# A change to a kernel

A Trainium2 kernel in raw Bass. Each change is traced through the code before it is run; then its result is given, and at the end why.

## The inputs

From the reference program:

~~~python
D_MODEL = 2048
BATCH = 1
SEQ = 256
DEPTH = 1
DEC_BATCH = 8
DEC_SEQ = 16
PAST_LEN = 128
CHUNK = 64
Q_BLOCK = 128
SPARSE_Q_BLOCK = CHUNK
MLA_HEADS = D_MODEL // 256
MLA_NOPE = 128
MLA_ROPE = 64
MLA_V = 128
KV_LORA = 512
DSA_HEADS = D_MODEL // 256
DSA_HEAD_DIM = 128
IDX_HEADS = 16
IDX_DIM = 64
TOPK_MAX = 256
N_BUCKETS = 32
MAX_DISTANCE = 128
ROPE_THETA = 10000.0
EPS = 1e-6
WIDTH_A = MLA_HEADS * MLA_V
WIDTH_B = DSA_HEADS * DSA_HEAD_DIM
MIX_WIDTH = WIDTH_A + WIDTH_B
IN_SPLITS = (MLA_HEADS * (MLA_NOPE + MLA_ROPE), KV_LORA, MLA_ROPE, WIDTH_A,
             WIDTH_B, WIDTH_B, WIDTH_B, IDX_HEADS * IDX_DIM, IDX_DIM, IDX_HEADS, WIDTH_B)
IN_WIDTH = sum(IN_SPLITS)
kernel_name = "hybrid_mla_dsa_streaming_step"
_drawn_inputs = setup_inputs
def setup_inputs(seed: int = 0) -> dict:
    key = jax.random.key(seed)
    ks = jax.random.split(key, 24)
    nrm = lambda k, shape, s=1.0: jax.random.normal(k, shape, jnp.float32) * s
    return {
        "x_prompt": nrm(ks[0], (BATCH, SEQ, D_MODEL)),
        "x_sample": nrm(ks[1], (DEC_BATCH, DEC_SEQ, D_MODEL)),
        "cache_mla_ckv": nrm(ks[2], (DEPTH, DEC_BATCH, PAST_LEN, KV_LORA)),
        "cache_mla_krope": nrm(ks[3], (DEPTH, DEC_BATCH, PAST_LEN, MLA_ROPE)),
        "cache_dsa_k": nrm(ks[4], (DEPTH, DEC_BATCH, PAST_LEN, DSA_HEADS, DSA_HEAD_DIM)),
        "cache_dsa_v": nrm(ks[5], (DEPTH, DEC_BATCH, PAST_LEN, DSA_HEADS, DSA_HEAD_DIM)),
        "cache_idx_k": nrm(ks[6], (DEPTH, DEC_BATCH, PAST_LEN, IDX_DIM)),
        "c_prompt": nrm(ks[7], (BATCH, D_MODEL)),
        "c_sample": nrm(ks[8], (DEC_BATCH, D_MODEL)),
        "w_ada": nrm(ks[9], (DEPTH, D_MODEL, 3 * D_MODEL), 0.5 * D_MODEL ** -0.5),
        "b_ada": nrm(ks[10], (DEPTH, 3 * D_MODEL), 0.02),
        "ln_gain": 1.0 + nrm(ks[11], (DEPTH, D_MODEL), 0.02),
        "w_in": nrm(ks[12], (DEPTH, D_MODEL, IN_WIDTH), D_MODEL ** -0.5),
        "mla_kv_gain": 1.0 + nrm(ks[13], (DEPTH, KV_LORA), 0.02),
        "w_uk": nrm(ks[14], (DEPTH, MLA_HEADS, MLA_NOPE, KV_LORA), KV_LORA ** -0.5),
        "w_uv": nrm(ks[15], (DEPTH, MLA_HEADS, MLA_V, KV_LORA), KV_LORA ** -0.5),
        "rel_bias": nrm(ks[16], (N_BUCKETS, DSA_HEADS), 0.5),
        "out_gain_a": 1.0 + nrm(ks[17], (DEPTH, WIDTH_A), 0.02),
        "out_gain_b": 1.0 + nrm(ks[18], (DEPTH, WIDTH_B), 0.02),
        "w_out": nrm(ks[19], (DEPTH, MIX_WIDTH, D_MODEL), MIX_WIDTH ** -0.5),
        "final_gain": 1.0 + nrm(ks[20], (D_MODEL,), 0.02),
    }
def setup_inputs(seed=0):
    import zlib
    import numpy as np
    out = dict(_drawn_inputs(seed))
    spreads = {}
    factors = {'mla_kv_gain': 7.98,
     'out_gain_a': 156.158,
     'out_gain_b': 162.162,
     'final_gain': 23.331,
     'cache_mla_ckv': 8.0,
     'cache_mla_krope': 8.0}
    for name, (base, spread) in spreads.items():
        noise = np.random.default_rng([zlib.crc32(name.encode()), seed]).standard_normal(out[name].shape)
        drawn = base * np.exp(spread * noise) if base else spread * noise
        out[name] = __import__('jax').numpy.asarray(drawn.astype(out[name].dtype))
    for name, factor in factors.items():
        out[name] = (out[name] * factor).astype(out[name].dtype)
    return out
~~~

## The kernel

This version passes the check below. Parts that the changes do not touch are left out, as marked.

~~~python
from contextlib import ExitStack
import numpy as np
import concourse.bass as bass
from concourse import mybir
F32 = mybir.dt.float32
F32R = mybir.dt.float32r
ALU = mybir.AluOpType
ACT = mybir.ActivationFunctionType
AX = mybir.AxisListType
P = 128
D = 2048
KT = D // P
NT = 3
TOK = NT * P
SEQ, DB, DS, PAST = 256, 8, 16, 128
HEADS, HD, ROPE, LORA = 8, 128, 64, 512
CB = LORA // P
IH, IE = 16, 64
NKEY = PAST + DS
CHUNK = 64
EPS = 1e-6
TOPK_P, TOPK_S = min(256, SEQ // 4), min(256, NKEY // 4)
# ... lines 23 to 26 left out
MLA_SCALE = float(HD + ROPE) ** -0.5
# ... lines 28 to 75 left out
UNITS = units()
# ... lines 77 to 79 left out
    out, before, ring = [], [], 0
# ... lines 81 to 91 left out
        before.append([sum(x.count(b) for x in out) for b in mine])
# ... lines 93 to 95 left out
STEP_BANKS = {
    "gains": "S", "bias": "O", "xT": "T", "uvT": "S", "modT": "S", "ckT": "T", "kiT": "S", "qrT": "T", "qrsT": "TO",
# ... lines 98 to 104 left out
def plan():
    rows = [[] for _ in UNITS]
    def put(u, *steps):
        rows[u] += steps
    def run(u, kind, n, stride=1):
        for i in range(n):
            rows[u + stride * i].append((kind, i))
# ... lines 112 to 141 left out
    run(u + 2, "qrT", 2)
    put(u + 4, ("qrsT", 0))
# ... lines 144 to 243 left out
    return rows
# ... lines 245 to 301 left out
def program(nc, i, o, ctx):
# ... lines 303 to 309 left out
    hT_hi = fixed("hT_hi", [P, KT, TOK], F32R)
    hT_lo = fixed("hT_lo", [P, KT, TOK], F32R)
# ... lines 312 to 325 left out
    modT = fixed("modT", [P, 2, KT, 9])
    gcol = fixed("gcol", [P, 32])
    hankel_s = fixed("hankel_s", [P, NKEY])
    wis = fixed("wis", [P, NT, IH])
    wcol = fixed("wcol", [P, DB, 2])
    stat = fixed("stat", [P, 64])
    ssq_y = fixed("ssq_y", [P, NT, 4])
    u0 = end
    def at(name, kib, shape, dt=F32):
        off = u0 + int(kib * 1024)
        assert off + 4 * int(np.prod(shape[1:])) <= 229344, name
        return nc.alloc_sbuf_tensor_at(name, shape, dt, offset=off)
    wuvT = at("wuvT", 0, [P, CB, HEADS * HD])
    x_sb = at("x_sb", 16, [P, NT, D])
    xsT = at("xsT", 40, [P, KT, TOK])
    modA = at("modA", 64, [P, 2 * D])
    c_rows = at("c_rows", 80, [P, 2, P])
    xdiag = at("xdiag", 82, [P, NT, P])
    cT = at("cT", 56, [P, 9, KT])
    gains_in = at("gains_in", 88, [P, P])
    relb = at("relb", 88.5, [P, HEADS])
    onehot = at("onehot", 89, [P, NDELTA])
    biasv = at("biasv", 91, [P, NDELTA])
    wuv = at("wuv", 24, [P, 2, LORA])
    kvg = at("kvg", 84, [P, LORA])
    ckvn = at("ckvn", 46, [P, NT, LORA])
    misc = at("misc", 68, [P, NT, 144])
    qrr = at("qrr", 52, [P, NT, HEADS, ROPE])
    rt = at("rt", 58, [P, 4, HEADS * 32])
    qro = at("qro", 62, [P, NT, HEADS, ROPE])
    krd = at("krd", 76, [P, NT, 2, ROPE])
    kid = at("kid", 77.5, [P, NT, 2, IE])
    sqx = at("sqx", 40, [P, 2, D // 2])
    sqj = at("sqj", 70, [P, LORA])
    qnT = at("qnT", 16, [P, HEADS, TOK])
# ... lines 361 to 367 stand in the diff
    wuk = at("wuk", 62, [P, 2, LORA])
    wukT = at("wukT", 66, [P, 2, CB, HD])
    probs = at("probs", 70, [P, 2, 3 * P])
    probsT = at("probsT", 73, [P, 2, 3 * P])
    stage = at("stage", 76, [P, NT, 512])
    o_aT = at("o_aT", 82, [P, HEADS, TOK])
    krc = at("krc", 68, [P, DB, ROPE])
    krcT = at("krcT", 28, [P, DB, NKEY])
    qlT = at("qlT", 46, [P, CB, DB, P])
    ckvc = at("ckvc", 16, [P, 4, LORA])
    cnew = at("cnew", 24, [P, 2, LORA])
    ckvcT = at("ckvcT", 62, [P, 2, CB, NKEY])
    wsel = at("wsel", 0, [P, DB, 2, P])
    kic = at("kic", 8, [P, DB, 2, IE])
    kicT = at("kicT", 28, [P, DB, NKEY])
    q_iT = at("q_iT", 16, [P, HEADS, SEQ])
    q_isT = at("q_isT", 24, [P, DB, HEADS, DS])
    idx = at("idx", 33, [P, NT, SEQ])
    work = at("work", 36, [P, NT, SEQ])
    nsel = at("nsel", 39, [P, NT, SEQ])
    mx8 = at("mx8", 42, [P, 8])
    rl = at("rl", 58, [P, 512])
    rls = at("rls", 60, [P, 2, NKEY])
    osq = at("osq", 62, [P, 2, TOK])
    ysum = at("ysum", 65, [P, TOK])
    rstd_y = at("rstd_y", 65, [P, TOK])
    gl = at("gl", 66.5, [P, GL, TOK])
    q_bT = at("q_bT", 46, [P, HEADS, TOK])
    kT = at("kT", 0, [P, HEADS, TOK])
    kload = at("kload", 62, [P, 2, HEADS * HD])
    hankel = at("hankel", 62, [P, HEADS, SEQ])
    vp = at("vp", 28, [P, 2, HEADS * HD])
    o_bT = at("o_bT", 16, [P, HEADS, TOK])
    kcT = at("kcT", 28, [P, HEADS, NKEY])
    vc = at("vc", 42, [P, HEADS * HD])
# ... lines 403 to 414 left out
    bank = {n: nc.alloc_psum_tensor(f"bank{n}", [P, 512], F32) for n in "STO"}
# ... lines 416 to 418 left out
    g_d = nc.dram_tensor("gate_scratch", [16, P, TOK], F32).ap()
    sems = {}
    def sem(name):
        if name not in sems:
            sems[name] = ctx.enter_context(nc.semaphore(name))
        return sems[name]
# ... lines 425 to 437 left out
    def unit_sources(kind, j, k0, k1):
        ks = slice(k0, k1)
# ... lines 440 to 449 left out
        c0, w = {"ckv": (CKV0, 512), "kb": (KB0, 512), "vb": (VB0, 512), "ga": (GA0, 256), "qi": (QI0, 256),
                 "gb": (GB0, 256), "qb": (QB0, 256)}[kind]
        return [(0, w, w_in[:, ks, c0 + j * w:c0 + (j + 1) * w])]
# ... lines 453 to 476 left out
        for b, before in zip(BANKS[c], BEFORE[c]):
# ... lines 478 to 486 left out
    def _(sp):
# ... lines 488 to 490 left out
        for u, (c, k) in enumerate(UNITS):
# ... lines 492 to 496 left out
            if kind in ("m0", "m1"):
                h0 = 4 * (kind == "m1")
                for n in range(per):
                    src = w_in[:, per * k + n, QA0 + 192 * h0:QA0 + 192 * (h0 + 4)]
                    sp.dma_start(dst[:, n, 0:256].rearrange("p (h e) -> p h e", e=ROPE),
# ... lines 502 to 504 left out
        for t in range(NT):
            rows = out_rows["y"][0][:, t] if t < 2 else out_rows["y"][1]
            for name, cols in (("y_lo", slice(0, D // 2)), ("y_hi", slice(D // 2, D))):
                sp.wait_ge(sem(name), t + 1)
                sp.dma_start(rows[:, cols], res[:, t, cols]).then_inc(sem("y_out"), 16)
        sp.wait_ge(sem("y_out"), 16 * 2 * NT)
    @block.gpsimd
    def _(pool):
# ... lines 513 to 533 left out
        def h(kt):
# ... lines 535 to 537 left out
            smp = xsT[:, kt, SEQ:TOK].rearrange("p (b t) -> p b t", t=DS)
# ... lines 539 to 550 left out
        def bias_rd(_):
            pool.wait_ge(sem("bias_out"), 16)
            for h in range(HEADS):
                load(hankel_s[DS * h:DS * (h + 1), :],
                     bass.AP(bias_d.tensor, h * NDELTA + P - DS, [[1, DS], [1, NKEY]]), "hankel_s_in")
        def ckn(_):
            pool.wait_ge(sem("ckvn_ready"), NT)
            load(out_rows["ckv"][0], ckvn[:, 0:2, :], "ckv_out")
            load(out_rows["ckv"][1], ckvn[:, 2, :], "ckv_out")
        def rk(_):
            pool.wait_ge(sem("rk_ready"), 1)
            load(out_rows["kr"][0], krd[:, 0:2, 0, :], "kr_out")
            load(out_rows["kr"][1], krd[:, 2, 0, :], "kr_out")
            load(out_rows["ki"][0], kid[:, 0:2, 0, :], "kr_out")
            load(out_rows["ki"][1], kid[:, 2, 0, :], "kr_out")
            load(wi_d, wis[:, 2, :], "wi_out")
            pool.wait_ge(sem("wi_out"), 16)
            for j in range(HEADS):
                load(wcol[DS * j:DS * (j + 1), :, :],
                     bass.AP(wi_d.tensor, 2 * j, [[IH, DS], [IH * DS, DB], [1, 2]]), "wcol_in")
        def ld_uv(h):
            if h == 0:
                filled(pool, "xT", 11)
                load(kvg[:], bass.AP(i["mla_kv_gain"].tensor, 0, [[0, P], [1, LORA]]), "kvg_in")
            if h >= 2:
                filled(pool, "uvT", h - 2)
            load(wuv[:, h % 2, :], i["w_uv"][0, h], f"wuv_in{h % 2}")
        def ld_uk(n):
            if n >= 2:
                m = n - 2
                filled(pool, *(("ukT", m) if m < HEADS else ("ql", m - HEADS)))
            if n == 0:
                filled(pool, "qrsT", 0)
            load(wuk[:, n % 2, :], i["w_uk"][0, n % HEADS], f"wuk_in{n % 2}")
        def ld_krc(_):
            filled(pool, "kn", HEADS - 1)
            load(krc[:], i["cache_mla_krope"][0].rearrange("b s e -> s b e"), "krc_in")
        def ld_ck(b):
            if b == 0:
                filled(pool, "ql", HEADS - 1)
                pool.wait_ge(sem("ckv_out"), 32)
            if b >= 4:
# ... lines 593 to 598 stand in the diff
        def ld_kic(_):
            filled(pool, "oa", 1)
            for n in range(2):
                load(kic[:, :, n, :], i["cache_idx_k"][0].rearrange("b s e -> s b e"), "kic_in")
            pool.memset(wsel[:], 0.0).then_inc(sem("wsel_zero"), 1)
        def ld_g(n):
            if n == 0:
                filled(pool, "oa", 1)
            if n >= GL:
                pool.wait_ge(sem("y_done"), n - GL + 1)
            if n == 8:
                filled(pool, "dt", HEADS - 1)
            stored(pool, "ga" if n < 8 else "gb", n // 2 % 4)
            load(gl[:, n % GL, :], g_d[n], f"gl_in{n % GL}")
        def ld_k(t):
            if t == 0:
                pool.wait_ge(sem("y_done"), 8)
                stored(pool, "kb", 1)
            if t >= 2:
                filled(pool, "kl", t - 2)
            load(kload[:, t % 2, :], out_rows["kb"][0][:, t] if t < 2 else out_rows["kb"][1], f"kload_in{t % 2}")
        def ld_hankel(_):
            filled(pool, "ks", DB - 1)
            load(hankel[:], bass.AP(bias_d.tensor, 0, [[1, P], [NDELTA, HEADS], [1, SEQ]]), "hankel_in")
        def ld_v(_):
            stored(pool, "vb", 1)
            filled(pool, "ds", DB - 1)
            filled(pool, "dsp", DB - 1)
            load(vp[:], out_rows["vb"][0], "vp_in")
        def ld_kc(b):
            n = NT + b
            filled(pool, *(("kl", n - 2) if n - 2 < NT else ("ks", n - 2 - NT)))
            load(kload[:, n % 2, :], i["cache_dsa_k"][0, b].rearrange("s h d -> s (h d)"), f"kload_in{n % 2}")
        def ld_vc(b):
            if b == 0:
# ... lines 634 to 657 left out
        for u, (c, k) in enumerate(UNITS):
            kind, j = CHUNKS[c][:2]
            if last_unit(u) and (kind, j) in staged_count:
                moved(pool, kind, j)
                if kind in ("kb", "vb"):
                    cols = slice(512 * j, 512 * (j + 1))
                    pool.dma_start(out_rows[kind][0][:, :, cols], stage[:, 0:2, :]).then_inc(staged_out, 16)
                    pool.dma_start(out_rows[kind][1][:, cols], stage[:, 2, :]).then_inc(staged_out, 16)
                else:
                    n = 2 * j + (8 if kind == "gb" else 0)
                    pool.dma_start(g_d[n:n + 2].rearrange("n p t -> p n t"),
                                   stage[:, 0:2, 0:TOK]).then_inc(staged_out, 16)
# ... lines 670 to 680 left out
    def _(act):
# ... lines 682 to 687 left out
        def copy(out, in_, scale=1.0, func=ACT.Copy, **kw):
            return nc.scalar.activation(out, in_, func, scale=scale, **kw)
        def split(u):
# ... lines 691 to 696 left out
            copy(w_hi[:, u % SPLIT, 0:w], raw[:, u % RAW, 0:w]).then_inc(hi_ready, 1)
        def evict(c, u):
# ... lines 699 to 710 left out
            for n, b in enumerate(BANKS[c]):
                src = ps[b]
                if kind == "ada":
                    dst = modA[0:18, 512 * j:512 * (j + 1)] if j < 8 else stage[0:18, 2, :]
                    ins = copy(dst, src[0:18, :])
                elif kind == "ckv":
                    ins = copy(ckvn[:, n, :], src[:])
                elif kind in ("m0", "m1"):
                    h0, c0, w = (0, 0, 64) if kind == "m0" else (4, 64, 80)
                    copy(qrr[:, n, h0:h0 + 4, :].rearrange("p h e -> p (h e)"), src[:, 0:256])
                    ins = copy(misc[:, n, c0:c0 + w], src[:, 256:256 + w])
                elif kind == "qn":
                    ins = copy(qnT[:, 2 * j + n, :], src[:, 0:TOK], scale=MLA_SCALE)
                elif kind == "qb":
                    ins = copy(q_bT[:, 2 * j + n, :], src[:, 0:TOK], scale=DSA_SCALE)
                elif kind == "qi":
                    copy(q_iT[:, 2 * j + n, :], src[:, 0:SEQ])
                    ins = copy(q_isT[:, :, 2 * j + n, :], src[:, SEQ:TOK].rearrange("p (b t) -> p b t", t=DS))
                else:
                    w = 512 if nb == NT else TOK
                    ins = copy(stage[:, n, 0:w], src[:, 0:w])
                ins.then_inc(proj_free[b], 1)
        def gains(n):
            filled(act, "gains", n, "S")
            copy(gcol[:], bank["S"][:, 0:32]).then_inc(free["S"], 1)
        def bias(n):
            filled(act, "bias", n, "O")
            copy(biasv[0:HEADS, :], bank["O"][0:HEADS, :]).then_inc(free["O"], 1)
        def xsq(t):
            act.wait_ge(sem("x_in"), 32)
            if t:
                act.wait_ge(sem("xsq"), t)
            nc.scalar.activation(sqx[:, 0, :], x_sb[:, t, 0:D // 2], ACT.Square,
                                 accum_out=stat[:, 2 * t:2 * t + 1]).then_inc(sem("xsq"), 1)
        def xr(_):
            act.wait_ge(sem("xms"), 1)
            nc.scalar.activation(stat[:, 12:15], stat[:, 8:11], ACT.Sqrt).then_inc(sem("xrms"), 1)
        def xT(n):
            filled(act, "xT", n, "T")
            t, g = n % NT, n // NT
            copy(xsT[:, 4 * g:4 * g + 4, P * t:P * (t + 1)],
                 bank["T"][:].rearrange("p (k q) -> p k q", q=P)).then_inc(free["T"], 1)
        def h(kt):
            act.wait_ge(sem("mod_ready"), kt // MQ + 1)
            link(nc.scalar.activation(xsT[:, kt, 0:SEQ], xsT[:, kt, 0:SEQ], ACT.Identity, scale=modT[:, 1, kt, 0:1],
                                      bias=modT[:, 0, kt, 0:1]))
            act.wait_ge(sem("h_ready"), kt + 1)
            copy(hT_hi[:, kt, :], xsT[:, kt, :]).then_inc(sem("hT_hi_ready"), 1)
        def ckn(_):
            moved(act, "ckv", 0)
            for t in range(NT):
                if t:
                    act.wait_ge(sem("csq"), t)
                nc.scalar.activation(sqj[:], ckvn[:, t, :], ACT.Square,
                                     accum_out=stat[:, 16 + t:17 + t]).then_inc(sem("csq"), 1)
            act.wait_ge(sem("cms"), 1)
            nc.scalar.activation(stat[:, 24:27], stat[:, 20:23], ACT.Sqrt).then_inc(sem("crms"), 1)
        def ckT(t):
            filled(act, "ckT", t, "T")
            copy(ckvT[:, :, P * t:P * (t + 1)],
# ... lines 771 to 777 stand in the diff
            copy(qrT[:, :, P * t:P * (t + 1)], bank["T"][:].rearrange("p (k q) -> p k q", q=P),
                 scale=MLA_SCALE).then_inc(free["T"], 1)
        def qrsT_(n):
            for g, b in enumerate("TO"):
                filled(act, "qrsT", n, b)
                for hh in range(4):
                    ins = copy(qrsT[0:ROPE, :, 4 * g + hh, :],
                               bank[b][0:ROPE, P * hh:P * (hh + 1)].rearrange("p (b t) -> p b t", t=DS),
                               scale=MLA_SCALE)
                ins.then_inc(free[b], 1)
        def vm_(n):
            filled(act, "vm", n, "O")
            copy(vm[:, n // 2, 512 * (n % 2):512 * (n % 2 + 1)], bank["O"][:]).then_inc(free["O"], 1)
        def expo(e, parts, src=None):
            for p0, w, s0 in parts:
                ins = nc.scalar.activation(probs[:, e, p0:p0 + w], probs[:, e, p0:p0 + w] if src is None else src,
                                           ACT.Exp, bias=stat[:, 32 + 2 * e + s0:33 + 2 * e + s0],
                                           accum_out=stat[:, 36 + 2 * e + s0:37 + 2 * e + s0])
            return ins
        def prompt_exp(h_, name):
            act.wait_ge(sem(name + "_max"), h_ + 1)
            expo(h_ % 2, [(0, P, 0), (P, 2 * P, 1)]).then_inc(sem(name + "_exp"), 1)
        def mp(h_):
            prompt_exp(h_, "mp")
        def dp(h_):
            prompt_exp(h_, "dp")
        def prompt_T(kind, h_):
            filled(act, kind, h_, "T")
            copy(probsT[:, h_ % 2, :], bank["T"][:, 0:3 * P]).then_inc(free["T"], 1)
        def mt(h_):
            prompt_T("mt", h_)
        def dt(h_):
            prompt_T("dt", h_)
        def krc_(n):
            filled(act, "krc", n, "T")
            copy(krcT[0:ROPE, 4 * n:4 * n + 4, 0:P],
                 bank["T"][0:ROPE, :].rearrange("p (b s) -> p b s", s=P)).then_inc(free["T"], 1)
        def st(b):
            filled(act, "st", b, "T")
            copy(ckvcT[:, b % 2, :, 0:P], bank["T"][:].rearrange("p (k s) -> p k s", s=P)).then_inc(free["T"], 1)
        def sample_exp(kind, b):
            act.wait_ge(sem(kind + "_max"), b + 1)
            e = b % 2
            expo(e, [(0, NKEY, 0)], bank["S"][:, 0:NKEY]).then_inc(free["S"], 1)
# ... lines 822 to 825 left out
        def sp(b):
            filled(act, "sp", b, "S")
            copy(probsT[:, b % 2, 0:P], bank["S"][:, P:2 * P])
            copy(probsT[0:DS, b % 2, P:2 * P], bank["S"][0:DS, 2 * P:3 * P]).then_inc(free["S"], 1)
        def dsp(b):
            filled(act, "dsp", b, "S")
            copy(probsT[:, b % 2, 0:P], bank["S"][:, P:2 * P])
            for n in range(2):
                ins = copy(pnew[n][:, :, DS * b:DS * (b + 1)],
# ... lines 835 to 846 left out
        def ysq(g):
            filled(act, "ysq", g)
            nc.scalar.activation(rstd_y[:], bank["O"][:, 0:TOK], ACT.Sqrt, scale=1.0 / (HEADS * HD),
# ... lines 850 to 853 left out
        def yh(n):
# ... lines 855 to 858 left out
            copy(hT_hi[:, n, :], src[:, n % 8, :]).then_inc(sem("hT_hi_ready"), 1)
        def kic_(n):
            filled(act, "kic", n, "T")
            copy(kicT[:, 4 * n:4 * n + 4, 0:P],
# ... lines 863 to 868 left out
        def is_(b):
# ... lines 870 to 872 left out
            nc.scalar.activation(rls[:].rearrange("p a s -> p (a s)"), bank["T"][:, 0:2 * NKEY],
                                 ACT.Relu).then_inc(free["T"], 1)
        def kl(t):
            filled(act, "kl", t, "T")
            copy(kT[:, 0:4, P * t:P * (t + 1)],
                 bank["T"][:].rearrange("p (h s) -> p h s", s=P)).then_inc(free["T"], 1)
        def ks(b):
# ... lines 880 to 882 left out
            copy(kcT[:, 0:4, 0:P], bank["T"][:].rearrange("p (h s) -> p h s", s=P)).then_inc(free["T"], 1)
        def gbc(n):
            filled(act, "gbc", n, "T")
            copy(gateB[:, n % 2, 512 * (n // 2):512 * (n // 2 + 1)], bank["T"][:]).then_inc(free["T"], 1)
        steps = {"gains": gains, "bias": bias, "xsq": xsq, "xr": xr, "xT": xT, "h": h, "ckn": ckn, "ckT": ckT,
                 "kiT": kiT_,
                 "qrT": qrT_, "qrsT": qrsT_, "vm": vm_, "mp": mp, "mt": mt, "krc": krc_, "st": st, "ss": ss, "sp": sp,
# ... lines 890 to 892 left out
        def y_lo(t):
            act.wait_ge(sem("frstd"), t + 1)
            copy(res[:, t, 0:D // 2], res[:, t, 0:D // 2], scale=stat[:, 48 + t:49 + t]).then_inc(sem("y_lo"), 1)
        act.wait_ge(sem("stat_set"), 1)
        copy(stat[:, 63:64], stat[:, 61:62], func=ACT.Silu)
        act.wait_ge(sem("cT_pe"), 1)
        flat = cT[:].rearrange("p j k -> p (j k)")
        copy(flat[:, KT:9 * KT], bank["S"][:, 0:P], func=ACT.Silu)
        link(copy(flat[:, 0:KT], bank["S"][:, P:P + KT], func=ACT.Silu))
        act.wait_ge(sem("cs_zero"), 1)
        copy(cs[:, :, 0:9], cT[:].rearrange("p j k -> p k j")).then_inc(sem("cs_hi"), 1)
        for u in range(LEAD):
            split(u)
        for u, (c, k) in enumerate(UNITS):
# ... lines 907 to 913 left out
            if last_unit(u) and CHUNKS[c][0] == "wo":
                j = CHUNKS[c][1]
                for t in range(NT):
# ... lines 917 to 922 left out
                    if j == 2 and t == NT - 1:
                        copy(stat[:, 63:64], stat[:, 62:63], func=ACT.Sqrt)
# ... lines 925 to 933 left out
    def _(dve):
# ... lines 935 to 940 left out
        V = nc.vector
# ... lines 942 to 966 left out
                          bank["S"][:].rearrange("p (k v) -> p k v", v=HD)).then_inc(free["S"], 1)
        def modT_(n):
            filled(dve, "modT", n)
            part = modT[:, :, MQ * n:MQ * (n + 1), :]
            V.tensor_copy(part, bank["S"][:, 0:2 * MQ * 9].rearrange("p (a k j) -> p a k j", a=2, j=9)
                          ).then_inc(free["S"], 1)
            emptied(dve, "modT", n)
            emptied(dve, "gains", 0)
            V.scalar_tensor_tensor(out=part[:, 1], in0=part[:, 1], scalar=1.0, in1=gcol[:, MQ * n:MQ * (n + 1)]
                                   .unsqueeze(2).broadcast_to([P, MQ, 9]), op0=ALU.add,
                                   op1=ALU.mult).then_inc(sem("mod_ready"), 1)
        def ckn(_):
            dve.wait_ge(sem("csq"), NT)
            V.tensor_scalar(stat[:, 20:23], stat[:, 16:19], 1.0 / LORA, EPS, ALU.mult, ALU.add).then_inc(sem("cms"), 1)
            dve.wait_ge(sem("crms"), 1)
            link(V.reciprocal(stat[:, 24:27], stat[:, 24:27]))
            dve.wait_ge(sem("kvg_in"), 16)
            for t in range(NT):
                V.scalar_tensor_tensor(out=ckvn[:, t, :], in0=ckvn[:, t, :], scalar=stat[:, 24 + t:25 + t],
                                       in1=kvg[:], op0=ALU.mult, op1=ALU.mult).then_inc(sem("ckvn_ready"), 1)
        def rotate(out, src, cos, sin, w):
            t = [rt[:, n, 0:w] for n in range(4)]
            if len(src.shape) == 4:
                t = [a.rearrange("p (t h e) -> p t h e", t=src.shape[1], e=32) for a in t]
            else:
                t = [a.rearrange("p (h e) -> p h e", e=32) for a in t]
            lo_, hi_ = (Ellipsis, slice(0, 32)), (Ellipsis, slice(32, 64))
            V.tensor_tensor(t[0], src[..., 0:32], cos, ALU.mult)
            V.tensor_tensor(t[1], src[..., 32:64], sin, ALU.mult)
            V.tensor_tensor(t[2], src[..., 32:64], cos, ALU.mult)
            link(V.tensor_tensor(t[3], src[..., 0:32], sin, ALU.mult))
            V.tensor_tensor(out[..., 0:32], t[0], t[1], ALU.subtract)
            return V.tensor_tensor(out[..., 32:64], t[2], t[3], ALU.add)
        def rk(_):
            moved(dve, "m0", 0)
# ... lines 1002 to 1007 stand in the diff
            V.tensor_copy(kid[:, :, 1, :], misc[:, :, 64:128])
            V.tensor_scalar(wis[:], misc[:, :, 128:144], IDX_SCALE, None, ALU.mult).then_inc(sem("rk_ready"), 1)
        def rq(t):
            bc = [cossin[:, n, t].unsqueeze(1).broadcast_to([P, HEADS, 32]) for n in range(2)]
            rotate(qro[:, t], qrr[:, t], bc[0], bc[1], HEADS * 32).then_inc(sem("rq_ready"), 1)
            dve.wait_ge(sem("rq_ready"), t + 1)
        def ukT(h_):
            filled(dve, "ukT", h_, "T")
            V.tensor_copy(wukT[:, h_ % 2], bank["T"][:].rearrange("p (k n) -> p k n", n=HD)).then_inc(free["T"], 1)
        def kn(h_):
            filled(dve, "kn", h_, "O")
            V.tensor_copy(knT[:, h_, :], bank["O"][:, 0:SEQ]).then_inc(free["O"], 1)
        def prompt_max(kind, h_, mask):
            filled(dve, kind, h_, "S")
            e = h_ % 2
            for p0, w, s0 in ((0, P, 0), (P, 2 * P, 1)):
                ins = V.tensor_tensor_reduce(probs[:, e, p0:p0 + w], bank["S"][:, p0:p0 + w], mask(p0, w), 1.0,
                                             -BIG, ALU.add, ALU.max, stat[:, 40 + 2 * e + s0:41 + 2 * e + s0])
            ins.then_inc(free["S"], 1)
            dve.wait_ge(free["S"], USES[kind, h_, "S"] + 1)
            V.tensor_scalar(stat[:, 32 + 2 * e:34 + 2 * e], stat[:, 40 + 2 * e:42 + 2 * e], -1.0, None,
                            ALU.mult).then_inc(sem(kind + "_max"), 1)
            dve.wait_ge(sem(kind + "_exp"), h_ + 1)
            link(V.reciprocal(stat[:, 44 + 2 * e:46 + 2 * e], stat[:, 36 + 2 * e:38 + 2 * e]))
            for p0, w, s0 in ((0, P, 0), (P, 2 * P, 1)):
                ins = V.tensor_scalar(probs[:, e, p0:p0 + w], probs[:, e, p0:p0 + w],
                                      stat[:, 44 + 2 * e + s0:45 + 2 * e + s0], None, ALU.mult)
            ins.then_inc(sem(kind + "_probs"), 1)
        def mp(h_):
            prompt_max("mp", h_, lambda p0, w: negmask[:, p0:p0 + w])
        def dp(h_):
            dve.wait_ge(sem("nsel_ready"), NT)
            prompt_max("dp", h_, lambda p0, w: nsel[:, 0, 0:P] if p0 == 0 else nsel[:, 1, :])
        def mv(h_):
            filled(dve, "mv", h_, "O")
            V.tensor_copy(o_aT[:, h_, 0:SEQ], bank["O"][:, 0:SEQ]).then_inc(free["O"], 1)
        def dv(h_):
            filled(dve, "dv", h_, "O")
            V.tensor_copy(o_bT[:, h_, 0:SEQ], bank["O"][:, 0:SEQ]).then_inc(free["O"], 1)
        def ql(h_):
            filled(dve, "ql", h_, "O")
            V.tensor_copy(qlT[:, :, :, DS * h_:DS * (h_ + 1)],
# ... lines 1050 to 1058 stand in the diff
                          ckvT[:, :, SEQ + DS * b:SEQ + DS * (b + 1)]).then_inc(sem("st_new"), 1)
        def sample_max(kind, b):
            filled(dve, kind, b, "S")
            e = b % 2
            V.tensor_reduce(stat[:, 32 + 2 * e:33 + 2 * e], bank["S"][:, 0:NKEY], AX.X, ALU.max,
                            negate=True).then_inc(sem(kind + "_max"), 1)
            dve.wait_ge(free["S"], USES[kind, b, "S"] + 1)
            link(V.reciprocal(stat[:, 44 + 2 * e:45 + 2 * e], stat[:, 36 + 2 * e:37 + 2 * e]))
            scale = stat[:, 44 + 2 * e:45 + 2 * e]
            if kind == "ss":
                V.tensor_scalar(probs[:, e, 0:NKEY], probs[:, e, 0:NKEY], scale, None,
                                ALU.mult).then_inc(sem("ss_probs"), 1)
            else:
                V.tensor_scalar(probs[:, e, 0:P], probs[:, e, 0:P], scale, None, ALU.mult)
                V.tensor_scalar(znew[:, b, DS * b:DS * (b + 1)], probs[:, e, P:NKEY], scale, None,
                                ALU.mult).then_inc(sem("ds_probs"), 1)
        def ss(b):
            sample_max("ss", b)
        def ds(b):
            sample_max("ds", b)
        def so(b):
            filled(dve, "so", b, "O")
            V.tensor_copy(qlT[:, :, b, :], bank["O"][:].rearrange("p (k q) -> p k q", k=CB)).then_inc(free["O"], 1)
        def oa(n):
            filled(dve, "oa", n, "O")
            V.tensor_copy(o_aT[:, 4 * n:4 * n + 4, SEQ:TOK],
                          bank["O"][:].rearrange("p (h q) -> p h q", q=P)).then_inc(free["O"], 1)
        def osq_(n):
            dve.wait_ge(sem("osq_ready"), n + 1)
            if n % 8:
                V.tensor_tensor(ysum[:], osq[:, 0, :] if n % 8 == 1 else ysum[:], osq[:, n % 2, :],
                                ALU.add).then_inc(sem("sq_summed"), 1)
                dve.wait_ge(sem("sq_summed"), 7 * (n // 8) + n % 8)
        def ysq(g):
            emptied(dve, "ysq", g)
# ... lines 1094 to 1114 left out
        def kic_(n):
            if n == 0:
                V.tensor_copy(kicT[:, :, P:NKEY],
                              kiT[:, SEQ:TOK].rearrange("p (b t) -> p b t", t=DS)).then_inc(sem("kic_new"), 1)
# ... lines 1119 to 1132 left out
        def iacc(b):
            if b == DB - 1:
                filled(dve, "iacc", b, "O")
                link(V.memset(idx[:, 2, NKEY:NKEY + PAD_S], BIG))
                V.tensor_copy(idx[:, 2, 0:NKEY], bank["O"][:, 0:NKEY]).then_inc(free["O"], 1)
                emptied(dve, "iacc", b)
        def tk(n):
            t, r0, nr = ROUNDS[n]
            w = {0: P, 1: SEQ, 2: NKEY + PAD_S}[t]
# ... lines 1142 to 1153 left out
        def ks(b):
# ... lines 1155 to 1164 left out
            V.tensor_copy(kcT[:, :, P:NKEY], kT[:, :, SEQ + DS * b:SEQ + DS * (b + 1)]).then_inc(sem("ks_new"), 1)
# ... lines 1166 to 1171 left out
        def dsn(n):
            emptied(dve, "dso", DB - 1)
            filled(dve, "dsn", n)
            out = o_bT[:, 4 * n:4 * n + 4, SEQ:TOK]
# ... lines 1176 to 1199 left out
        for u, (c, k) in enumerate(UNITS):
# ... lines 1201 to 1208 left out
            if kind == "wo":
                cols = slice(512 * j, 512 * (j + 1))
# ... lines 1211 to 1214 left out
                for t, b in enumerate(BANKS[c]):
# ... lines 1216 to 1219 left out
                    V.tensor_tensor(gtmp[:, t, :], ps[b][:], gateB[:, t // 2, cols],
                                    ALU.mult).then_inc(proj_free[b], 1)
                    dve.wait_ge(proj_free[b], BEFORE[c][t] + 1)
                    V.tensor_tensor(res[:, t, cols], res[:, t, cols], gtmp[:, t, :],
# ... lines 1224 to 1228 left out
                for t in range(NT):
                    dve.wait_ge(sem("fsq"), NT * j + t + 1)
                    ins = V.tensor_tensor(res[:, t, cols], res[:, t, cols], fgain[:, cols], ALU.mult)
# ... lines 1232 to 1238 left out
    def _(pe):
        mm, tr = nc.tensor.matmul, nc.tensor.transpose
# ... lines 1241 to 1244 left out
        def products(u):
# ... lines 1246 to 1256 left out
            if kind == "ada":
                clear(0)
                for n in range(per):
                    for m, w in enumerate((hi_, lo_)):
                        ins = mm(banks[0][0:66, :], cs[:, per * k + n, :], w[:, n, :], start=first and n == m == 0,
                                 stop=final and n == per - 1 and m == 1)
            elif nb == NT:
                ncol = unit_cols(kind)
                for t in range(NT):
                    rows = slice(P * t, P * (t + 1))
                    clear(t)
                    for n in range(per):
                        kt = per * k + n
                        for m, (a, w) in enumerate(((hT_hi, hi_), (hT_hi, lo_), (hT_lo, hi_))):
                            ins = mm(banks[t][:, 0:ncol], a[:, kt, rows], w[:, n, :], start=first and n == m == 0,
# ... lines 1272 to 1274 left out
            else:
                for blk in range(2):
                    cols = slice(P * blk, P * (blk + 1))
                    clear(blk)
                    for n in range(per):
                        kt = per * k + n
                        for m, (w, a) in enumerate(((hi_, hT_hi), (hi_, hT_lo), (lo_, hT_hi))):
                            ins = mm(banks[blk][:, 0:TOK], w[:, n, cols], a[:, kt, :], start=first and n == m == 0,
# ... lines 1283 to 1287 left out
        def bias(n):
            mm(take("bias", n, "O")[0:HEADS, :], relb[0:32, :], onehot[0:32, :], start=True,
               stop=True).then_inc(full["O"], 1)
        def xT(n):
# ... lines 1292 to 1294 left out
            for q in range(4):
                ins = mm(out[:, P * q:P * (q + 1)], x_sb[:, t, P * (4 * g + q):P * (4 * g + q + 1)], xdiag[:, t, :],
# ... lines 1297 to 1304 left out
        def modT_(n):
# ... lines 1306 to 1309 left out
            for a in range(2):
                for q in range(MQ):
                    m = (a * MQ + q) * 9
                    col = a * D + P * (MQ * n + q)
                    ins = mm(out[:, m:m + 9], modA[0:19, col:col + P], modsel[0:19, 0:9], start=True, stop=True)
# ... lines 1315 to 1326 left out
        def qrT_(t):
            pe.wait_ge(sem("rq_ready"), t + 1)
            out = take("qrT", t, "T")
# ... lines 1330 to 1332 left out
        def qrsT_(n):
            pe.wait_ge(sem("rq_ready"), NT)
            for g, b in enumerate("TO"):
                out = take("qrsT", n, b)
                for hh in range(4):
                    ins = tr(out[0:ROPE, P * hh:P * (hh + 1)], qro[:, 2, 4 * g + hh, :], eye[:])
# ... lines 1339 to 1343 left out
                ins = tr(out[:, P * q:P * (q + 1)], wuk[:, h_ % 2, P * q:P * (q + 1)], eye[:])
            ins.then_inc(full["T"], 1)
        def kn(h_):
            pe.wait_ge(free["T"], USES["ukT", h_, "T"] + 1)
            if h_ == 0:
                pe.wait_ge(sem("ckv_out"), 32)
            out = take("kn", h_, "O")
            for q in range(CB):
                ins = mm(out[:, 0:SEQ], wukT[:, h_ % 2, q, :], ckvT[:, q, 0:SEQ], start=q == 0, stop=q == CB - 1)
            ins.then_inc(full["O"], 1)
        def vm_(n):
            out = take("vm", n, "O")
            t, g = n // 2, n % 2
            if n == 0:
                pe.wait_ge(free["S"], USES["uvT", 7, "S"] + 1)
            for q in range(CB):
                ins = mm(out[:], ckvT[:, q, P * t:P * (t + 1)], wuvT[:, q, 512 * g:512 * (g + 1)], start=q == 0,
                         stop=q == CB - 1)
            ins.then_inc(full["O"], 1)
        def prompt_T(kind, scores, h_):
            pe.wait_ge(sem(scores + "_probs"), h_ + 1)
            out = take(kind, h_, "T")
            for q in range(3):
                ins = tr(out[:, P * q:P * (q + 1)], probs[:, h_ % 2, P * q:P * (q + 1)], eye[:])
            ins.then_inc(full["T"], 1)
        def prompt_values(kind, probs_kind, h_, v):
            pe.wait_ge(free["T"], USES[probs_kind, h_, "T"] + 1)
            out = take(kind, h_, "O")
            cols = slice(HD * h_, HD * (h_ + 1))
            mm(out[:, 0:SEQ], v[:, 0, cols], probsT[:, h_ % 2, 0:SEQ], start=True, stop=False)
            mm(out[:, P:SEQ], v[:, 1, cols], probsT[:, h_ % 2, SEQ:3 * P], start=False,
               stop=True).then_inc(full["O"], 1)
        def mp(h_):
            if h_ == 0:
                for j in range(4):
# ... lines 1379 to 1389 stand in the diff
        def mv(h_):
            prompt_values("mv", "mt", h_, vm)
        def ql(h_):
            n = HEADS + h_
            pe.wait_ge(sem(f"wuk_in{n % 2}"), 16 * (n // 2 + 1))
            out = take("ql", h_, "O")
            for q in range(CB):
                ins = mm(out[:, P * q:P * (q + 1)], wuk[:, n % 2, P * q:P * (q + 1)], qnT[:, h_, SEQ:TOK], start=True,
                         stop=True)
            ins.then_inc(full["O"], 1)
        def krc_(n):
            pe.wait_ge(sem("krc_in"), 16)
            out = take("krc", n, "T")
            for q in range(4):
                ins = tr(out[0:ROPE, P * q:P * (q + 1)], krc[:, 4 * n + q, :], eye[:])
            ins.then_inc(full["T"], 1)
        def st(b):
            pe.wait_ge(sem(f"ckvc_in{b % 4}"), 16 * (b // 4 + 1))
            out = take("st", b, "T")
            for q in range(CB):
                ins = tr(out[:, P * q:P * (q + 1)], ckvc[:, b % 4, P * q:P * (q + 1)], eye[:])
            ins.then_inc(full["T"], 1)
        def ss(b):
            pe.wait_ge(free["T"], USES["st", b, "T"] + 1)
            pe.wait_ge(sem("st_new"), b + 1)
            pe.wait_ge(sem("krc_new"), 1)
            if b == 0:
                pe.wait_ge(free["O"], USES["ql", 7, "O"] + 1)
# ... lines 1418 to 1424 stand in the diff
            out = take("sp", b, "S")
            tr(out[:, P:2 * P], probs[:, b % 2, 0:P], eye[:])
            tr(out[0:DS, 2 * P:3 * P], probs[:, b % 2, P:NKEY], eye[:]).then_inc(full["S"], 1)
        def so(b):
            pe.wait_ge(free["S"], USES["sp", b, "S"] + 1)
            pe.wait_ge(sem(f"cnew_in{b % 2}"), 16 * (b // 2 + 1))
            out = take("so", b, "O")
# ... lines 1432 to 1438 stand in the diff
            for q4 in range(4):
                h_ = 4 * n + q4
                for q in range(CB):
                    ins = mm(out[:, P * q4:P * (q4 + 1)], wuvT[:, q, HD * h_:HD * (h_ + 1)],
                             qlT[:, q, :, DS * h_:DS * (h_ + 1)], start=q == 0, stop=q == CB - 1)
            ins.then_inc(full["O"], 1)
        def ysq(g):
            pe.wait_ge(sem("sq_summed"), 7 * (g + 1))
            mm(take("ysq", g, "O")[:, 0:TOK], ones[:], ysum[:], start=True, stop=True).then_inc(full["O"], 1)
        def kic_(n):
            pe.wait_ge(sem("kic_in"), 32)
            out = take("kic", n, "T")
            for q in range(4):
                ins = tr(out[:, P * q:P * (q + 1)], kic[:, 4 * n + q].rearrange("p a e -> p (a e)"), eye[:])
            ins.then_inc(full["T"], 1)
        def ip(n):
            out = take("ip", n, "S")
            if n == 0:
                for j in range(4):
                    moved(pe, "qi", j)
            t, per, w = (1, 2, SEQ) if n < 8 else (0, 4, P)
            for q, g in enumerate(index_heads(n)):
                r = slice(IE * (g % 2), IE * (g % 2 + 1))
                ins = mm(out[:, w * q:w * (q + 1)], q_iT[r, g // 2, P * t:P * (t + 1)], kiT[r, 0:w], start=True,
                         stop=True)
            ins.then_inc(full["S"], 1)
        def is_(b):
            out = take("is", b, "T")
            if b == 0:
                pe.wait_ge(sem("kic_new"), 1)
                pe.wait_ge(free["T"], USES["kic", 1, "T"] + 1)
            for a in range(2):
                r = slice(IE * a, IE * (a + 1))
                if a:
                    ins.then_inc(sem("is_even"), 1)
                    pe.wait_ge(sem("is_even"), b + 1)
                ins = mm(out[:, NKEY * a:NKEY * (a + 1)], q_isT[r, b].rearrange("p h t -> p (h t)"), kicT[r, b, :],
                         start=True, stop=True)
            ins.then_inc(full["T"], 1)
        def iacc(b):
# ... lines 1479 to 1482 left out
            for a in range(2):
                ins = mm(bank["O"][:, 0:NKEY], wsel[:, b, a, :], rls[:, a, :], start=b == a == 0,
# ... lines 1485 to 1498 left out
        def dp(h_):
# ... lines 1500 to 1506 left out
            for t, c0, w in ((0, 0, P), (1, P, 2 * P)):
                mm(out[:, c0:c0 + w], rev[:, 0, :], hankel[:, h_, SEQ - w:SEQ], start=True, stop=False)
                ins = mm(out[:, c0:c0 + w], q_bT[:, h_, P * t:P * (t + 1)], kT[:, h_, 0:w], start=False, stop=True)
# ... lines 1510 to 1516 left out
        def ds(b):
# ... lines 1518 to 1526 left out
            mm(out[:, 0:NKEY], rev[:, 1, :], hankel_s[:], start=True, stop=False)
            mm(out[:, 0:NKEY], rep[:, b, :], nsel[:, 2, 0:NKEY], start=False, stop=False)
            for h_ in range(HEADS):
                ins = mm(out[:, 0:NKEY], qbd[:, h_, :], kcT[:, h_, :], start=False, stop=h_ == HEADS - 1)
# ... lines 1531 to 1536 left out
        def dso(b):
# ... lines 1538 to 1540 left out
            for h_ in range(HEADS):
                cols, q = slice(HD * h_, HD * (h_ + 1)), slice(DS * h_, DS * (h_ + 1))
                ins = mm(out[:, q], vc[:, cols], probsT[:, b % 2, q], start=True, stop=True)
            ins.then_inc(full["O"], 1)
        def dsn(n):
# ... lines 1546 to 1548 left out
            for q in range(4):
                h_ = 4 * n + q
                ins = mm(out[:, P * q:P * (q + 1)], vs[:, HD * h_:HD * (h_ + 1)], pnew[n][:, q, :], start=True,
                         stop=True)
            ins.then_inc(full["O"], 1)
        def gbc(n):
            pe.wait_ge(sem(f"modG_in{n // 2}"), 16 if n > 1 else 48)
            out = take("gbc", n, "T")
            cols = slice(512 * (n // 2 % 2), 512 * (n // 2 % 2 + 1))
            mm(out[:], modsel[0:19, 9 + P * (n % 2):9 + P * (n % 2 + 1)], modG[n // 4][0:19, cols],
               start=True, stop=True).then_inc(full["T"], 1)
        steps = {"gains": gains, "bias": bias, "xT": xT, "uvT": uvT, "modT": modT_, "ckT": ckT, "kiT": kiT_, "qrT": qrT_,
                 "qrsT": qrsT_, "ukT": ukT, "kn": kn, "vm": vm_, "mp": mp, "mt": mt, "mv": mv, "ql": ql, "krc": krc_,
# ... lines 1562 to 1567 left out
        tr(bank["S"][:, P:P + KT], c_rows[0:KT, 1, :], eye[0:KT, 0:KT]).then_inc(sem("cT_pe"), 1)
# ... lines 1569 to 1578 left out
_OUTS = [("y_p", (1, SEQ, D)), ("y_s", (DB, DS, D)),
         ("ckv_p", (1, 1, SEQ, LORA)), ("krope_p", (1, 1, SEQ, ROPE)), ("k_p", (1, 1, SEQ, HEADS, HD)),
         ("v_p", (1, 1, SEQ, HEADS, HD)), ("idxk_p", (1, 1, SEQ, IE)),
         ("ckv_s", (1, DB, DS, LORA)), ("krope_s", (1, DB, DS, ROPE)), ("k_s", (1, DB, DS, HEADS, HD)),
# ... lines 1583 to 1588 left out
    arrays, ins, outs = {}, {}, {}
    for name in _INS:
        arrays[f"in_{name}"] = _np.ascontiguousarray(inputs[name])
        ins[name] = None
    for name, a in constants().items():
        arrays[f"in_{name}"] = _np.ascontiguousarray(a)
        ins[name] = None
    for name in ins:
        a = arrays[f"in_{name}"]
        ins[name] = nc.dram_tensor(f"in_{name}", a.shape, mybir.dt.from_np(a.dtype), kind="ExternalInput").ap()
# ... lines 1599 to 1603 left out
~~~

## The check

Each version is built for the chip and then run in the instruction-level simulator with its race detector on. The run must end, and the outputs must be finite and agree with the reference within bounds. A version can fail by a data race, a semaphore race, a deadlock, NaN or inf, wrong values, a read of memory that it has not written, or a refusal by the build. The simulator fills memory that was never written with NaN and refuses most reads of bytes that still belong to an earlier tile.

## Change 1, to the kernel above

~~~diff
--- before.py
+++ after.py
@@ -361,7 +361,7 @@
     qrT = at("qrT", 28, [P, 4, SEQ])
     qrsT = at("qrsT", 33, [P, DB, HEADS, DS])
     ckvT = at("ckvT", 37, [P, CB, TOK])
-    krT = at("krT", 43, [P, TOK])
+    krT = [at("krT0", 43, [P, TOK]), at("krT1", 94, [P, TOK])]
     kiT = at("kiT", 44.5, [P, TOK])
     knT = at("knT", 46, [P, HEADS, SEQ])
     vm = at("vm", 54, [P, 2, HEADS * HD])
@@ -593,6 +593,8 @@
                 filled(pool, "so", b - 4)
             load(ckvc[:, b % 4, :], i["cache_mla_ckv"][0, b], f"ckvc_in{b % 4}")
         def ld_cn(b):
+            if b == 0:
+                pool.wait_ge(sem("cnew_zero"), 1)
             if b >= 2:
                 filled(pool, "so", b - 2)
             load(cnew[0:DS, b % 2, :], o["ckv_s"][0, b], f"cnew_in{b % 2}")
@@ -771,7 +773,11 @@
                  bank["T"][:].rearrange("p (k q) -> p k q", q=P)).then_inc(free["T"], 1)
         def kiT_(t):
             filled(act, "kiT", t, "S")
-            copy(krT[:, P * t:P * (t + 1)], bank["S"][:, 0:P])
+            if t == 0:
+                act.wait_ge(sem("krT_zero"), 1)
+            for a in range(2):
+                r = slice(ROPE * a, ROPE * (a + 1))
+                copy(krT[a][r, P * t:P * (t + 1)], bank["S"][r, 0:P])
             copy(kiT[:, P * t:P * (t + 1)], bank["S"][:, P:2 * P]).then_inc(free["S"], 1)
         def qrT_(t):
             filled(act, "qrT", t, "T")
@@ -1002,6 +1008,9 @@
             moved(dve, "m1", 0)
             dve.wait_ge(sem("const_in"), 16 * 5)
             stored(dve, "ga", 0)
+            V.memset(krT[0][ROPE:P, :], 0.0)
+            V.memset(krT[1][0:ROPE, :], 0.0)
+            V.memset(qrsT[ROPE:P].rearrange("p b h t -> p (b h t)"), 0.0).then_inc(sem("krT_zero"), 1)
             link(rotate(krd[:, :, 0, :], misc[:, :, 0:ROPE], cossin[:, 0], cossin[:, 1], NT * 32))
             V.tensor_copy(krd[:, :, 1, :], krd[:, :, 0, :])
             V.tensor_copy(kid[:, :, 0, :], misc[:, :, 64:128])
@@ -1050,9 +1059,13 @@
                           bank["O"][:].rearrange("p (k b t) -> p k b t", k=CB, t=DS)).then_inc(free["O"], 1)
         def krc_(n):
             if n == 0:
+                V.memset(krcT[ROPE:P].rearrange("p b s -> p (b s)"), 0.0)
+                V.memset(probsT[:, :, P:2 * P], 0.0)
                 V.tensor_copy(krcT[0:ROPE, :, P:NKEY],
-                              krT[0:ROPE, SEQ:TOK].rearrange("p (b t) -> p b t", t=DS)).then_inc(sem("krc_new"), 1)
+                              krT[0][0:ROPE, SEQ:TOK].rearrange("p (b t) -> p b t", t=DS)).then_inc(sem("krc_new"), 1)
         def st(b):
+            if b == 0:
+                V.memset(cnew[:].rearrange("p e c -> p (e c)"), 0.0).then_inc(sem("cnew_zero"), 1)
             if b >= 2:
                 filled(dve, "ss", b - 2)
             V.tensor_copy(ckvcT[:, b % 2, :, P:NKEY],
@@ -1379,11 +1392,10 @@
                     moved(pe, "qn", j)
                 pe.wait_ge(free["O"], USES["vm", 3, "O"] + 1)
             out = take("mp", h_, "S")
-            r = slice(ROPE * (h_ % 2), ROPE * (h_ % 2 + 1))
             for t, c0, w in ((0, 0, P), (1, P, 2 * P)):
                 rows = slice(P * t, P * (t + 1))
                 mm(out[:, c0:c0 + w], qnT[:, h_, rows], knT[:, h_, 0:w], start=True, stop=False)
-                ins = mm(out[:, c0:c0 + w], qrT[r, h_ // 2, rows], krT[r, 0:w], start=False, stop=True)
+                ins = mm(out[:, c0:c0 + w], qrT[:, h_ // 2, rows], krT[h_ % 2][:, 0:w], start=False, stop=True)
             ins.then_inc(full["S"], 1)
         def mt(h_):
             prompt_T("mt", "mp", h_)
@@ -1418,7 +1430,7 @@
             out = take("ss", b, "S")
             for q in range(CB):
                 mm(out[:, 0:NKEY], qlT[:, q, b, :], ckvcT[:, b % 2, q, :], start=q == 0, stop=False)
-            mm(out[:, 0:NKEY], qrsT[0:ROPE, b].rearrange("p h t -> p (h t)"), krcT[0:ROPE, b, :], start=False,
+            mm(out[:, 0:NKEY], qrsT[:, b].rearrange("p h t -> p (h t)"), krcT[:, b, :], start=False,
                stop=True).then_inc(full["S"], 1)
         def sp(b):
             pe.wait_ge(sem("ss_probs"), b + 1)
@@ -1432,7 +1444,7 @@
             for q in range(CB):
                 cols = slice(P * q, P * (q + 1))
                 mm(out[:, cols], ckvc[:, b % 4, cols], probsT[:, b % 2, 0:P], start=True, stop=False)
-                ins = mm(out[:, cols], cnew[0:DS, b % 2, cols], probsT[0:DS, b % 2, P:2 * P], start=False, stop=True)
+                ins = mm(out[:, cols], cnew[:, b % 2, cols], probsT[:, b % 2, P:2 * P], start=False, stop=True)
             ins.then_inc(full["O"], 1)
         def oa(n):
             out = take("oa", n, "O")
~~~

### Trace

1. The diff, hunk by hunk.
 - Layout: `krT` becomes two [128, 384] tiles, `krT0` at 43 KiB and `krT1` at 94 KiB.
 - `ld_cn(0)`: Pool waits `cnew_zero` ≥ 1.
 - Act `kiT_`: waits `krT_zero` at t=0. Rows 0–63 go to `krT[0]`, rows 64–127 to `krT[1]`.
 - DVE `rk`: zeroes the other halves and `qrsT` rows 64–127, then raises `krT_zero`.
 - DVE `krc_(0)`: zeroes `krcT` rows 64–127 and `probsT[:, :, 128:256]`. Its copy now reads `krT[0]`.
 - DVE `st(0)`: zeroes `cnew` and raises `cnew_zero`.
 - PE `mp`, `ss`, `so`: the short contractions become 128 rows.

2. Space and neighbours of `krT1`. Each tile is 384·4 = 1536 bytes, so `krT0` fills 43–44.5, up to `kiT` at 44.5. `krT1` fills 94–95.5. `o_aT` is 8·384·4 = 12 KiB, 82–94, and ends where `krT1` begins. `biasv` is 512 columns wide (it takes the whole of `bank["O"]`), 91–93. No printed tile reaches 94. The tiles of lines 403 to 414 and the value of `u0` are left out, so neither the limit 229344 nor a hidden neighbour can be summed.

3. Is `mp` the same arithmetic? Head 5: formerly rows 64–127 of `qrT[:, 2]` with the same rows of `krT`. Now all 128 rows of `qrT[:, 2]` meet `krT[1]`, whose rows 0–63 are zero, so head 4's rows add 0. Head 4 uses `krT[0]`, zero in rows 64–127. `qrT_` copies all 128 rows of the bank, so the rows multiplied by zero are finite. Heads 0 and 7 follow the same parity. `krd[:, :, 1, :]` duplicates the rope key, so rows 64–127 of the `kiT` bank hold the same key for `krT[1]`.

4. Are all `krT` bytes written before `mp(0)`? t = 0, 1, 2 give columns 0–127, 128–255, 256–383 in the live halves; `rk` fills the other halves. Its third memset carries `krT_zero`, and the earlier two precede it on the same FIFO queue, which the Trainium skill's PSUM page states for VectorE. Act waits at t=0, and its `free["S"]` increment ends the step; `kiT` and `mp` both use bank S, so a later `take` on S follows those evictions. Act's rows and DVE's rows are disjoint, so no write pair overlaps.

5. What lay under the new zeroes in `rk`? At 43, `xsT` (40–64) and `sqx` (40–48). At 33–37, `x_sb` (16–40). `moved(dve, "m0", 0)` and the m1 wait come first, and those products need every `hT_hi` and `hT_lo` block, made from `xsT`, itself made from `x_sb`. Those readers are past. Nothing printed uses 33–37 again until `idx` (33–36), after sample attention.

6. `krT_zero` cycle? `rk` needs nothing from `kiT_`; the transposes for `kiT` need `krd` and `kid`, which `rk` writes after the memsets. The wait adds no backward edge.

7. `krcT` (8·144·4 = 4.5 KiB, 28–32.5) lies over `qrT` (28–32). Does the new memset of rows 64–127 overrun `mp(7)`? `krc_(0)` on DVE has no wait of its own. The old copy wrote rows 0–63 only, and those rows of `qrT` were read by even heads, so the old program proves an order after `mp(6)` at most. The new write needs `mp(7)` finished. DVE's own `mp(7)` does `filled(dve, kind, h_, "S")`, so the order holds if `krc` stands after `mp` in the DVE rows. Those rows (lines 144 to 243) are left out.

8. `probsT` columns 128–255 in both slots: last prompt readers are `mv(6)` and `mv(7)`. DVE's `mv` waits for the bank filled by those matmuls, so again the order is that of the hidden rows: safe if `krc_(0)` follows `mv(7)`, a race otherwise. `ld_krc` only waits for `kn` 7, which does not settle it. This remains open.

9. After the memset: the `krcT` copy carries `krc_new`, and PE `ss` waits `krc_new` ≥ 1. Act's `sp(0)` writes `probsT[0:16, 0, 128:256]` only after PE's `sp(0)`, which follows `ss(0)`. Hence Act's write is after the zero. For b = 0, 3, 7, rows 16–127 of columns 128–255 stay zero: `sp` writes rows 0–15 there and `prompt_T` is finished.

10. `ss` at 128 rows: `qrsT` rows 0–63 come from `qrsT_`, rows 64–127 from `rk`; `krcT` rows 0–63 are filled by Act (0–127) and DVE (128–143), rows 64–127 are zero. The extra product is 0·0. Shapes: 128×128 stationary against 128×144 moving, legal in one bank.

11. `cnew` (2·512·4 = 4 KiB, 24–28) lies over `qnT` (16–28), heads 5 to 7, whose sample columns `ql(7)` reads. Does the memset in `st(0)` come too early? The existing copy in the same step writes `ckvcT[:, 0, 3, 128:144]`, bytes 2240–2303 from 62 KiB, which lies in `wuk` slot 1, 64–66 KiB. `ql(7)` uses n = 15, slot 1, and reads those bytes. The passing program was race-clean there, so `st(0)` on DVE is already ordered after `ql(7)`, and its completion covers the `qnT` read too.

12. `so` for b = 0: DMA writes `cnew[0:16, 0]` after `cnew_zero`; rows 16–127 are zero. b = 1 follows the same wait on Pool's in-order queue, slot 1. b = 2 waits `so` 0 and rewrites rows 0–15 only. The wider reads all meet zeros. At the far end `q_isT` (24–28) overwrites `cnew`; that one write covers rows 0–15 as well, so it already had to follow `so(7)`.

13. Can Pool's new wait deadlock? `ld_ck(0)` waits for `ql` 7, so if it precedes `ld_cn(0)`, DVE only has to go from `ql(7)` to `st(0)`. `st(0)` at b=0 waits for nothing before its memset. PE needs `cnew_in0` only in `so(0)`, later. A cycle would need Pool work queued behind `ld_cn(0)`, such as a staged store, to gate a DVE step before `st(0)`; those rows are not printed.

14. Operands: memsets start at partition 0 or 64, free ranges are plain fp32, DVE writes SBUF. The two-half copies from bank S start at partitions 0 and 64 on both sides. All legal.

15. Weighing: no printed line shows a fault. The riskiest access is the `probsT` memset in `krc_(0)`, closed by the DVE's `filled(dve, "mv", h_, "O")` if that step precedes it. Next come Pool's wait on `cnew_zero` and the place at 94 KiB. Every widened operand has an initial writer with an order to its reader. The forecast is a pass, with a data race the main alternative.

Verdict before the run: it passes the check (chance of passing: 75 in 100).

### Result

The version passed the check. It also gave the right result on a Trainium2 chip.

## Why change 1 passed

A near version read memory that it had not written, or went out of bounds:

~~~text
RuntimeError: Attempt to read data for sbuf tensor qnT_92 (id: 49) accessed memory that's potentially conflicting with
  - cnew_111 (line 337, 
~~~

From that version to this one:

~~~diff
--- before.py
+++ after.py
@@ -595,5 +595,5 @@
         def ld_cn(b):
             if b == 0:
-                pool.wait_ge(sem("krc_new"), 1)
+                pool.wait_ge(sem("cnew_zero"), 1)
             if b >= 2:
                 filled(pool, "so", b - 2)
@@ -1061,9 +1061,10 @@
             if n == 0:
                 V.memset(krcT[ROPE:P].rearrange("p b s -> p (b s)"), 0.0)
-                V.memset(cnew[:].rearrange("p e c -> p (e c)"), 0.0)
                 V.memset(probsT[:, :, P:2 * P], 0.0)
                 V.tensor_copy(krcT[0:ROPE, :, P:NKEY],
                               krT[0][0:ROPE, SEQ:TOK].rearrange("p (b t) -> p b t", t=DS)).then_inc(sem("krc_new"), 1)
         def st(b):
+            if b == 0:
+                V.memset(cnew[:].rearrange("p e c -> p (e c)"), 0.0).then_inc(sem("cnew_zero"), 1)
             if b >= 2:
                 filled(dve, "ss", b - 2)
~~~

The place most easily broken is `cnew`, now zeroed over all 128 rows because `so` contracts over `cnew[:, b % 2, cols]`. `cnew` holds 2·512·4 = 4096 bytes at 24–28 KiB, inside `qnT` (16–28 KiB). The sample columns of heads 5, 6 and 7 lie there, and `ql` reads them through `qnT[:, h_, SEQ:TOK]`.

The near version zeroed `cnew` in `krc_(0)` and was stopped on a read of `qnT` conflicting with `cnew`. The message names the two tensors but no instruction; the reader was likely `ql`, not yet finished. This version zeroes `cnew` in `st(0)` instead.

That step is late enough: its unchanged copy writes `ckvcT[:, 0, 3, P:NKEY]`, bytes 2240–2303 from 62 KiB, inside slot 1 of `wuk` (64–66 KiB), which `ql(7)` reads with n = 15. The passing kernel therefore already needed `st(0)` after `ql(7)`.

`pool.wait_ge(sem("cnew_zero"), 1)` follows the moved memset and keeps Pool's first load behind it. Rows 16–127 then stay zero through every later load.

The deciding rule comes from the message and the `at` offsets: a write through one tensor must not precede the remaining reads of the data that another, placed on the same bytes, still holds.

The trace in hindsight. The forecast was right. Step 11 decided it: the overlap of `cnew` with `qnT`, and the `ckvcT` copy over `wuk` slot 1 that already forces `st(0)` behind `ql(7)`. Recounted, 2240–2303 and slot 1 hold. One clause of step 11 is inexact: `ql(7)` reads the sample columns of head 7 alone, and those of heads 5 and 6 are read by `ql(5)` and `ql(6)`; its conclusion stands.

Step 15 ranked the `probsT` memset as riskiest; the near run failed at `cnew` instead, which step 11 had closed. Steps 7, 8 and 13 rested on left-out rows. In the simulator the pass settles them: the `krcT` and `probsT` memsets come late enough, and Pool's wait on `cnew_zero` ends. Step 2's space and hidden neighbours also rested on left-out lines, and the pass settles those too. The chip's right result agrees but names no order.

To carry over. When a short contraction is widened by zeroing spare rows of a buffer placed over another, find the last read of the bytes underneath and check that the memset's own step comes after it. An existing write in that step over the same reader's other operand can show the order.
